# A change to a kernel

A Trainium2 kernel in raw Bass. Each change is traced through the code before it is run; then its result is given, and at the end why.

## The inputs

From the reference program:

~~~python
D_MODEL = 1024
BATCH = 1
SEQ = 256
DEPTH = 2
CHUNK = 64
N_MIXERS = 2
N_SSD_LAYERS = (DEPTH + 1) // 2
N_ATTN_LAYERS = DEPTH // 2
EPS = 1e-6
SSD_EXPAND = 2
SSD_D_INNER = SSD_EXPAND * D_MODEL
SSD_HEAD_DIM = 64
SSD_HEADS = SSD_D_INNER // SSD_HEAD_DIM
SSD_GROUPS = 4
SSD_HEADS_PER_GROUP = SSD_HEADS // SSD_GROUPS
SSD_STATE = 128
SSD_CONV = 4
SSD_CONV_CH = SSD_D_INNER + 2 * SSD_GROUPS * SSD_STATE
SSD_IN = SSD_D_INNER + SSD_CONV_CH + SSD_HEADS
ATTN_HEADS = 8
ATTN_HEAD_DIM = D_MODEL // ATTN_HEADS // 2
ATTN_V_DIM = 2 * ATTN_HEAD_DIM
ATTN_IN = 3 * D_MODEL
ROPE_THETA = 500000.0
ROPE_DIM = ATTN_HEAD_DIM // 4
Q_BLOCK = 128
D_FF = 2816
FFN_CONV = 3
N_A = DEPTH // 2
N_B = DEPTH - N_A
MEM_LEN = 256
MEM_HEADS = 4
MEM_HEAD_DIM = D_MODEL // 8
MEM_WIDTH = MEM_HEADS * MEM_HEAD_DIM
CONV_DIM = D_MODEL
CONV_WIDTH = 3
FOX_HEADS = 8
FOX_HEAD_DIM = D_MODEL // FOX_HEADS
FOX_WIDTH = FOX_HEADS * FOX_HEAD_DIM
D_FF_2 = ((8 * D_MODEL // 3 + 255) // 256) * 256
def setup_inputs(seed=0):
    out = dict(first_inputs(seed))
    for name, value in second_inputs(seed + 1).items():
        if name != "x":
            out[name + "_2"] = value
    return out
def setup_inputs(seed=0):
    import zlib
    import numpy as np
    out = dict(_drawn_inputs(seed))
    spreads = {}
    factors = {'ssd_conv_b': 2.775,
     'attn_q_norm_g': 2.885,
     'attn_k_norm_g': 2.957,
     'attn_lk1': 3.189,
     'attn_lk2': 5.004,
     'attn_subln_g': 3.048,
     'ffn_conv_b': 3.653,
     'ffn_norm_2': 4.304,
     'mix_norm_2': 2.909,
     'mem_norm_2': 8.0,
     'kv_norm_2': 8.0,
     'final_norm_2': 2.731}
    for name, (base, spread) in spreads.items():
        noise = np.random.default_rng([zlib.crc32(name.encode()), seed]).standard_normal(out[name].shape)
        drawn = base * np.exp(spread * noise) if base else spread * noise
        out[name] = __import__('jax').numpy.asarray(drawn.astype(out[name].dtype))
    for name, factor in factors.items():
        out[name] = (out[name] * factor).astype(out[name].dtype)
    return out
~~~

## The kernel

This version passes the check below. Parts that the changes do not touch are left out, as marked.

~~~python
import math
from contextlib import ExitStack, contextmanager
import numpy as np
import concourse.bass as bass
from concourse import mybir
F32 = mybir.dt.float32
F32R = mybir.dt.float32r
I32 = mybir.dt.int32
ACT = mybir.ActivationFunctionType
ALU = mybir.AluOpType
AX_X = mybir.AxisListType.X
P = 128
T = 256
TH = T // P
D = 1024
DK = D // P
EPS = 1e-6
RING = 3
SSD_ORDER = [("xbc", j) for j in (8, 9, 10, 11, 0, 1)] + [("z", 0), ("xbc", 2), ("xbc", 3), ("z", 1), ("xbc", 4), ("xbc", 5),
             ("z", 2), ("xbc", 6), ("xbc", 7), ("z", 3)]
GATE_PARTS = (6, 7, 7, 7, 5)
# ... lines 22 to 27 left out
KV_PARTS = (4, 3) * 8
# ... lines 29 to 32 left out
JOINT_UPS = (3, 3, 2, 2, 2, 2, 2, 2, 2, 2, 2)
# ... lines 34 to 37 left out
SSD_INNER, SSD_GROUPS, SSD_STATE, SSD_HEADS, SSD_HD, SSD_TAPS = 2048, 4, 128, 32, 64, 4
# ... lines 39 to 43 left out
SSD_XBC = SSD_INNER + 2 * SSD_GROUPS * SSD_STATE
FF = 2816
FT = FF // P
FU = FT // 2
ATT_HEADS, ATT_HD = 8, 64
# ... lines 49 to 55 left out
VALUE_COLUMNS = (10, 12, 14)
# ... lines 57 to 59 left out
        self.sem, self.n, self.step, self.loop, self.per = sem, start, step, None, 0
    def value(self, ahead=0):
        v = (self.n + ahead) * self.step
        return v if self.loop is None else v + self.loop * (self.per * self.step)
    def plus(self):
        self.n += 1
        return self.step
    def next(self, n=1):
        self.n += n
        return self.value()
# ... lines 70 to 74 left out
        self.eng, self.sem, self.all = eng, sem, {}
# ... lines 76 to 146 left out
def build_program(nc, A, out):
    with ExitStack() as ctx:
# ... lines 149 to 155 left out
        raw = sb("raw_weights", [P, RING, 2048])
        w_hi = sb("weights_hi", [P, RING, 2048], F32R)
        w_lo = sb("weights_lo", [P, RING, 2048], F32R)
# ... lines 159 to 162 left out
        h_hi, h_lo = h[:, :, 0, :], h[:, :, 1, :]
# ... lines 164 to 186 left out
        S = sb("scratch", [P, 7168])
# ... lines 188 to 196 left out
        ps = ctx.enter_context(nc.psum_tensor("ps", [P, 8, 512], F32))
# ... lines 198 to 229 left out
        v_last = proj[:, 8:16, :].rearrange("p (a k) t -> p a (k t)", a=TH)
# ... lines 231 to 256 left out
        def bank(b, n=2):
# ... lines 258 to 267 left out
        def vcol(name, i):
            return vec[:, bass.ds(COL[name] + i, 1)]
# ... lines 270 to 466 left out
        def _(pe):
# ... lines 468 to 531 left out
            def up_unit(first=False, ks=range(DK), b=None, reused=True, split=True, by_token=False, freed=None):
# ... lines 533 to 541 left out
                for k in ks:
                    if first:
                        pe.wait_ge(h_ready.sem, h_ready.next())
                    for a in range(2):
                        o = ps[:, 4 + s if b is None else b, a * T:(a + 1) * T]
                        if by_token:
# ... lines 548 to 551 left out
                            last = mm(o, h_lo[:, k, tok], wh[:, k, :], start=False, stop=(k == DK - 1),
                                      skip_group_check=True)
# ... lines 554 to 563 left out
            def wide_unit(b, first=False, ks=range(DK), reused=False):
                s = slot[0]
                if ks[0] == 0:
                    pe.wait_ge(lo_split.sem, lo_split.next())
                    if reused:
                        pe.wait_ge(evacuated.sem, evacuated.value(-1))
                    evacuated.n += 1
                wh = w_hi[:, s, :].rearrange("p (k n) -> p k n", k=DK)
                wl = w_lo[:, s, :].rearrange("p (k n) -> p k n", k=DK)
                for k in ks:
                    if first:
                        pe.wait_ge(h_ready.sem, h_ready.next())
                    for a in range(2):
                        mm(ps[:, b + a, :], wh[:, k, a * P:(a + 1) * P], h[:, k, :, :].rearrange("p c t -> p (c t)"),
                           start=(k == 0), stop=False, skip_group_check=True)
                        last = mm(ps[:, b + a, 0:T], wl[:, k, a * P:(a + 1) * P], h_hi[:, k, :],
                                  start=False, stop=(k == DK - 1), skip_group_check=True)
                if ks[-1] == DK - 1:
                    last.then_inc(su_done.sem, su_done.plus())
                    slot[0] = (s + 1) % RING
# ... lines 584 to 588 left out
            def down_unit(first=False, last=False, ms=range(DK), begin=True, end=True):
                s = slot[0]
                if begin:
                    pe.wait_ge(lo_split.sem, lo_split.next())
# ... lines 593 to 595 left out
                for m in ms:
                    o = ps[:, m // 2, (m % 2) * T:(m % 2 + 1) * T]
                    for k in range(2):
                        hi, lo = wh[:, k, m * P:(m + 1) * P], wl[:, k, m * P:(m + 1) * P]
                        mm(o, hi, act_hi[:, s, k, :], start=(first and k == 0 and m % 2 == 0), stop=False,
                           skip_group_check=True)
# ... lines 602 to 629 left out
            def ups(n):
                up_unit(first=True)
                second_up()
                more_ups(n - 2)
            def downs(n):
                down_unit(first=True)
                trips = (n - 2) // RING if n >= 2 + 2 * RING else 0
                if trips:
                    with c.repeat(trips, {lo_split: RING, hid_ready: RING, su_done: RING}):
                        for _ in range(RING):
                            down_unit()
                for _ in range(n - 2 - RING * trips):
                    down_unit()
                down_unit(last=True)
            def ffn(stats=True, third=lambda: None, before_last_bank=None):
                wide_unit(4, first=True)
                if stats:
                    wide_unit(6, ks=range(DK // 2))
                    norm_sum(b=FFN_STAT)
                    wide_unit(6, ks=range(DK // 2, DK))
                else:
                    turn_small(FOX_HEADS, FFN_STAT)
                    wide_unit(6)
                wide_unit(0)
                third()
                wide_unit(6, reused=True)
                pe.wait_ge(evacuated.sem, evacuated.value(-1))
                if before_last_bank:
                    down_unit(first=True, ms=range(DK - 2), end=False)
                    before_last_bank()
                    down_unit(first=True, ms=range(DK - 2, DK), begin=False)
                else:
                    down_unit(first=True)
                with c.repeat(FU - 4, {lo_split: 3, evacuated: 2, su_done: 3, hid_ready: 1}):
                    wide_unit(4, reused=True)
                    wide_unit(6, reused=True)
                    down_unit()
                for _ in range(2):
                    wide_unit(4, reused=True)
                    wide_unit(6, reused=True)
                down_unit()
                down_unit()
                down_unit(last=True)
# ... lines 673 to 703 left out
            def small_product(n):
# ... lines 705 to 710 left out
                last.then_inc(small_done.sem, small_done.plus())
# ... lines 712 to 741 left out
            def state_out(g, b):
                pe.wait_ge(state_ready.sem, state_ready.next())
# ... lines 744 to 758 stand in the diff
                        mm(o[:, P:T], x_tok[g % 2][1][:, h, :], m[:, P:T], start=False, stop=True,
                           skip_group_check=True)
                        last = mm(o[:, 0:P], x_tok[g % 2][0][:, h, :], m[:, 0:P], start=False, stop=True,
                                  skip_group_check=True)
                    last.then_inc(y_done.sem, y_done.plus())
                def parts(t, halfway=lambda: None):
                    if t < len(GATE_PARTS):
                        part = sum(GATE_PARTS[:t])
                        for k in range(part, part + GATE_PARTS[t]):
                            if k == part + GATE_PARTS[t] // 2:
# ... lines 769 to 790 left out
                    last.then_inc(group_sum.sem, group_sum.plus())
                for t in range(SSD_STEPS):
# ... lines 793 to 798 stand in the diff
                        pe.wait_ge(in_ready.sem, in_ready.next(2))
                        turn_x(g + 1, 0, 6)
# ... lines 801 to 888 left out
            pe.wait_ge(half_split.sem, half_split.next())
            up_unit(first=True, ks=range(DK // 2), split=False)
            pe.wait_ge(lo_split.sem, lo_split.next())
            up_unit(first=True, ks=range(DK // 2, DK))
# ... lines 893 to 904 stand in the diff
            small_product(SSD_HEADS)
            more_ups(2)
            turn_small(SSD_HEADS, total=ssd_small_sum)
            up_unit()
# ... lines 909 to 954 left out
            def diff_step(t):
                part = sum(KV_PARTS[:t])
# ... lines 957 to 973 left out
            ffn()
# ... lines 975 to 982 left out
                down_unit(last=(j == 3))
# ... lines 984 to 992 stand in the diff
                mm(ps[0:8, b, 0:P], log_f[:, 0, :], upper[:], start=True, stop=True)
# ... lines 994 to 997 left out
                mm(ps[:, b, T + 8:T + 16], upper[:], log_f[:, 1, :], start=False,
                   stop=True).then_inc(cum_f_done.sem, cum_f_done.plus())
            def gate_sums_read():
                pe.wait_ge(cum_f_read.sem, cum_f_read.next())
            ffn(stats=False, third=gate_sums, before_last_bank=gate_sums_read)
            up_unit(first=True, b=JOINT_UP_BANKS[0], reused=False)
            second_up(b=JOINT_UP_BANKS[1])
            up_unit(b=JOINT_UP_BANKS[2], reused=False)
            pe.wait_ge(evacuated.sem, evacuated.value(-1))
            def query_parts(t):
                part = sum(JOINT_UPS[:t])
                for k in range(part, part + JOINT_UPS[t]):
                    up_unit(ks=range(k % DK, k % DK + 1), b=JOINT_UP_BANKS[3 + k // DK])
# ... lines 1011 to 1037 left out
        def _(act):
# ... lines 1039 to 1060 left out
            h_hi_made = c("h_hi_made")
            half_made = c("half_made")
            half_sin = c("half_sin")
            hi_split = c("hi_split")
            hidden_ready = c("hidden_ready")
            in_ready = c("in_ready")
            small_done = c("small_done")
# ... lines 1068 to 1124 left out
            def split(s):
                act.wait_ge(landed[s].sem, landed[s].next())
                f(w_hi[:, s, :], raw[:, s, :], ACT.Copy).then_inc(hi_split.sem, hi_split.plus())
            def split_next(trips=1):
                if unit[0] + RING < UNITS:
                    split(slot[0])
                unit[0] += trips
                slot[0] = (slot[0] + 1) % RING
# ... lines 1133 to 1141 left out
            def units(n, work=lambda j, s: None, j0=0, late=lambda j, s: None, **extra):
                trips = n // RING if n >= 2 * RING else 0
                if trips:
                    with c.repeat(trips, per_trip(**{k: RING * v for k, v in extra.items()})) as i:
                        for j in range(RING):
                            act.wait_ge(su_done.sem, su_done.next())
                            s = slot[0]
                            work(i * RING + (j0 + j), s)
                            split_next(trips)
                            late(i * RING + (j0 + j), s)
                for j in range(j0 + trips * RING, j0 + n):
                    one_unit(work, j, late)
# ... lines 1154 to 1166 left out
            def skip(j, s):
                act.wait_ge(evacuated.sem, evacuated.next())
            def logs_and_exps():
                nc.scalar.preload_act_table_set("natural_log_exp_and_others")
            def inverse_root(dst, src, scale):
                f(dst, src, ACT.Ln, bias=eps_col, scale=scale).then_inc(step.sem, step.plus())
# ... lines 1173 to 1177 left out
            def copy_low(w, b):
                f(f_in[:, w, :, :], low_part(b), ACT.Copy).then_inc(low_copied.sem, low_copied.plus())
            def norm(gain, g0, again=False, h=True, stats=True, renew=True, src=x, sq=squares, ahead=False,
                     wide=True, columns=None):
                for b in range(4):
                    if not again:
                        act.wait_ge(x_ready.sem, x_ready.next())
                    for k in (2 * b, 2 * b + 1):
                        if h:
                            f(h_hi[:, k, :], src[:, k, :], ACT.Copy,
                              scale=vcol(gain, g0 + k)).then_inc(h_hi_made.sem, h_hi_made.plus())
                if stats:
                    f(sq, src[:], ACT.Square).then_inc(squares_made.sem, squares_made.plus())
                if renew is True:
                    split_next()
                elif renew:
                    renew()
                if ahead:
                    act.wait_ge(su_done.sem, su_done.next())
                    if wide:
                        copy_low(0, 4)
                    split_next()
                if stats:
                    logs_and_exps()
                    act.wait_ge(stat_done.sem, stat_done.next())
                    inverse_root(rstd[:], ps[:, FFN_STAT if ahead else STAT, 0:T], 1.0 / D).then_inc(rstd_ready.sem, rstd_ready.plus())
                    if columns:
                        root_columns(columns)
            def feed(src, j, s):
                f(act_hi[:, s, :, :], src[:, 2 * j:2 * j + 2, :],
                  ACT.Copy).then_inc(act_hi_made.sem, act_hi_made.plus())
            def downs(n, src, order=None, ready=lambda j: None, fed=0, split_ahead=False):
# ... lines 1210 to 1215 left out
                for j in range(n - 1):
                    act.wait_ge(su_done.sem, su_done.next())
                    if split_ahead:
                        split_next()
                    if j + RING < n:
                        give(j + RING)
                    if not split_ahead:
                        split_next()
            def ffn(conv=None, ahead=True):
                def tap_and_bias(w, tile):
                    columns()
                    for a in range(2):
                        last = f(f_out[:, w, a, :], f_in[:, w, a, :], ACT.Identity,
                                 scale=vcol("ffn_conv_w", conv * 6 * FT + 4 * FT + a + tile),
                                 bias=vcol("ffn_conv_b", conv * 2 * FT + a + tile))
                    last.then_inc(conv_base.sem, conv_base.plus())
                wide = conv is None
                def gate(j, b=4, renewed=False):
                    if not renewed:
                        act.wait_ge(su_done.sem, su_done.next())
                        if wide:
                            copy_low(0, b)
                    act.wait_ge(evacuated.sem, evacuated.next())
                    if conv is None:
                        f(f_out[:, 0, :, :], f_in[:, 0, :, :], ACT.Silu).then_inc(gate_act.sem, gate_act.plus())
                    else:
                        tap_and_bias(0, j * 2)
                    if not renewed:
                        split_next()
# ... lines 1245 to 1255 left out
                def give(s):
                    act.wait_ge(hidden_ready.sem, hidden_ready.next())
                    f(act_hi[:, s, :, :], hidden, ACT.Copy).then_inc(act_hi_made.sem, act_hi_made.plus())
                extra = dict(evacuated=2, gate_act=1, hidden_ready=1, act_hi_made=1)
                if wide:
                    extra.update(low_copied=2)
                if conv is not None:
                    extra.update(conv_base=2, gate_ready=1)
                def trip(j, s, b=4):
                    gate(j, b)
                    up(j)
                    act.wait_ge(su_done.sem, su_done.next())
                    give(s)
                    split_next()
                gate(0, renewed=ahead)
                up(0)
                give((first + 1) % RING)
                trip(1, (first + 1) % RING, 0)
                u0 = unit[0]
                with c.repeat(FU - 5, per_trip(**extra)) as i:
                    trip(i + 2, (first + 1) % RING)
                unit[0] = u0 + 3 * (FU - 5)
                trip(FU - 3, first)
                for j in (FU - 2, FU - 1):
                    gate(j)
# ... lines 1281 to 1285 left out
            def softmax_attention(kinds, between=lambda n: None):
# ... lines 1287 to 1303 left out
                def copy_turned(n):
# ... lines 1305 to 1307 left out
                    f(probs_t[n % 2][:, 0:nk], ps[:, turned_bank(kind), 0:nk],
                      ACT.Copy).then_inc(probs_copied.sem, probs_copied.plus())
                def copy_out(n):
                    kind, h, _ = steps[n]
                    act.wait_ge(out_done.sem, out_done.next())
                    f(proj[:, attention(kind)[2] + h, :], ps[:, 7, 0:T], ACT.Copy).then_inc(out_read.sem, out_read.plus())
# ... lines 1314 to 1326 left out
            def softplus(sp=sp):
# ... lines 1328 to 1331 left out
                f(sp[2], sp[1], ACT.Exp, scale=-1.0).then_inc(sp_exp.sem, sp_exp.plus())
                act.wait_ge(sp_one.sem, sp_one.next())
                f(sp[4], sp[3], ACT.Ln).then_inc(sp_ln.sem, sp_ln.plus())
            def small_weights():
                act.wait_ge(small_landed.sem, small_landed.next())
                f(small_hi[:], small_raw[:], ACT.Copy).then_inc(small_hi_made.sem, small_hi_made.plus())
# ... lines 1338 to 1348 left out
            def conv_xbc(j, s):
# ... lines 1350 to 1354 left out
                for a in range(2):
                    last = f(o[:, a, :], conv_in[:, a, :], ACT.Identity,
                             scale=vcol("ssd_conv_w", j * 2 + (3 * SSD_XBC // P + a)),
                             bias=vcol("ssd_conv_b", j * 2 + a))
                last.then_inc(conv_base.sem, conv_base.plus())
            def silu_xbc(j, s):
# ... lines 1361 to 1369 stand in the diff
                    f(x[:, 2 * b:2 * b + 2, :], bank(b), ACT.Copy).then_inc(x_ready.sem, 1)
                act.wait_ge(x_ready.sem, x_ready.next())
                for k in (2 * b, 2 * b + 1):
                    f(h_hi[:, k, :], x[:, k, :], ACT.Copy,
                      scale=vcol("norm_mix_g", k)).then_inc(h_hi_made.sem, h_hi_made.plus())
# ... lines 1375 to 1377 left out
            split_half(0).then_inc(half_made.sem, half_made.plus())
            act.wait_ge(setup_read.sem, 1)
            take_input(0)
            take_input(1)
            act.wait_ge(landed[0].sem, landed[0].next())
# ... lines 1383 to 1389 stand in the diff
            act.wait_ge(stat_done.sem, stat_done.next())
            inverse_root(rstd[:], ps[:, STAT, 0:T], 1.0 / D).then_inc(rstd_ready.sem, rstd_ready.plus())
# ... lines 1392 to 1408 left out
            def take_x(g, a, b):
                act.wait_ge(turned.sem, TURNED_BEFORE_X + 2 * g + a + 1)
                f(flat(x_tok[g % 2][a]), ps[:, b, :], ACT.Copy).then_inc(x_taken.sem, x_taken.plus())
            def state_copy(g, b):
                act.wait_ge(state_done.sem, state_done.next())
                f(state[g % 2], ps[:, b, :], ACT.Copy).then_inc(state_ready.sem, state_ready.plus())
# ... lines 1415 to 1448 left out
            def group_root(g):
                rs = group_rs[g % 3]
                act.wait_ge(group_sum.sem, group_sum.next())
                f(rs, ps[:, 5, 0:T], ACT.Ln, bias=eps_col,
                  scale=1.0 / (SSD_INNER // SSD_GROUPS)).then_inc(step.sem, step.plus())
# ... lines 1454 to 1535 left out
            half_h_read = c("half_h_read")
            act.wait_ge(half_h_read.sem, half_h_read.next())
            for k in range(DK):
                if k == DK // 2:
                    act.wait_ge(su_done.sem, su_done.next())
                f(h_hi[:, k, :], mem_raw[:, k, :], ACT.Copy,
                  scale=vcol("mem_norm_2", k)).then_inc(h_hi_made.sem, h_hi_made.plus())
# ... lines 1543 to 1547 left out
            heads_out, out_slot = proj[:, 24:32, :], (slot[0] + 8) % RING
# ... lines 1549 to 1599 left out
            units(4, late=feed_convolved, evacuated=1)
            downs(4, gated_out, ready=convolved, fed=RING)
            norm("ffn_norm_2", DK, ahead=True)
            ffn()
            act.wait_ge(small_free.sem, small_free.next())
            w_small_f = A["w_kvf_2"].rearrange("(k p) n -> p k n", p=P)[:, :, 2 * D:]
            act.dma_start(small_raw[:, :, 0:FOX_HEADS], w_small_f).then_inc(sem("small_landed"), 16)
            norm("kv_norm_2", 0, columns=VALUE_COLUMNS[2])
# ... lines 1608 to 1616 stand in the diff
            act.wait_ge(cum_f_read.sem, cum_f_read.next())
            act.dma_start(key_store, neg_cum[0:FOX_HEADS, :]).then_inc(keys_stored.sem, keys_stored.plus())
            one_unit(late=skip)
            act.wait_ge(keys_stored.sem, keys_stored.value())
# ... lines 1621 to 1623 left out
            one_unit(late=skip)
# ... lines 1625 to 1650 left out
            for b in range(2):
                f(out_tok[:, 1, 512 * b:512 * b + 512], ps[:, 2 * b + 1, :], ACT.Copy,
                  scale=cols[:, 9:10]).then_inc(second_ready.sem, second_ready.plus())
        @block.vector
        def _(dve):
            v = nc.vector
            tt, stt, ts = v.tensor_tensor, v.scalar_tensor_tensor, v.tensor_scalar
# ... lines 1658 to 1686 left out
            h_hi_made = c("h_hi_made")
            h_ready = c("h_ready")
            half_made = c("half_made")
            half_split = c("half_split")
            half_sin = c("half_sin")
            hi_split = c("hi_split")
# ... lines 1693 to 1697 left out
            lo_split = c("lo_split")
            low_copied = c("low_copied")
            log_f_ready = c("log_f_ready")
            mask_ready = c("mask_ready")
# ... lines 1702 to 1746 left out
            def f32(ap):
                return ap.bitcast(F32)
# ... lines 1749 to 1757 left out
            def split(s):
                dve.wait_ge(hi_split.sem, hi_split.next())
                tt(w_lo[:, s, :], raw[:, s, :], f32(w_hi[:, s, :]),
                   ALU.subtract).then_inc(lo_split.sem, lo_split.plus())
            def split_next(trips=1):
                if unit[0] + RING < UNITS:
                    split(slot[0])
                unit[0] += trips
                slot[0] = (slot[0] + 1) % RING
# ... lines 1767 to 1772 left out
            def units(n, work, j0=0, **extra):
                trips = n // RING if n >= 2 * RING else 0
                if trips:
                    with c.repeat(trips, per_trip(**{k: RING * m for k, m in extra.items()})) as i:
                        for j in range(RING):
                            dve.wait_ge(su_done.sem, su_done.next())
                            work(i * RING + (j0 + j), slot[0])
                            split_next(trips)
                for j in range(j0 + trips * RING, j0 + n):
                    one_unit(work, j)
# ... lines 1783 to 1798 left out
            def scale(w):
# ... lines 1800 to 1806 left out
            def by_token(dst, b, at):
                tt(dst, bank(b), each(cols[:, at:at + 2], T), ALU.mult).then_inc(evacuated.sem, evacuated.plus())
# ... lines 1809 to 1813 left out
            def residual(scale=1.0):
                def take(b):
                    dve.wait_ge(bank_summed.sem, bank_summed.next())
                    t = x[:, 2 * b:2 * b + 2, :]
                    stt(t, bank(b), scale, t, ALU.mult, ALU.add).then_inc(x_ready.sem, x_ready.plus())
# ... lines 1819 to 1825 left out
            def norm(gain, g0, take=None, stats=True, renew=True, src=x, sq=squares, total=partial,
                     ahead=False, wide=True):
                for b in range(5):
                    if take and b < 4:
                        take(b)
                    for k in (2 * b - 2, 2 * b - 1):
                        if gain and k >= 0:
                            dve.wait_ge(h_hi_made.sem, h_hi_made.next())
                            stt(h_lo[:, k, :], src[:, k, :], vcol(gain, g0 + k), f32(h_hi[:, k, :]),
                                ALU.mult, ALU.subtract).then_inc(h_ready.sem, h_ready.plus())
                if take and renew is True:
                    split_next()
                if stats:
                    dve.wait_ge(squares_made.sem, squares_made.next())
                    add_chunks(sq, total)
                if renew is True:
                    split_next()
                elif renew:
                    renew()
                if ahead:
                    dve.wait_ge(su_done.sem, su_done.next())
                    if wide:
                        merge(0, 4)
                    split_next()
                if stats:
                    dve.wait_ge(rstd_ready.sem, rstd_ready.next())
            def feed(src, j, s):
                dve.wait_ge(act_hi_made.sem, act_hi_made.next())
                tt(act_lo[:, s, :, :], src[:, 2 * j:2 * j + 2, :], f32(act_hi[:, s, :, :]),
                   ALU.subtract).then_inc(hid_ready.sem, hid_ready.plus())
            def downs(n, src, order=None, prepare=lambda j: None, behind=False, fed=0, split_ahead=False):
# ... lines 1857 to 1864 left out
                for j in range(n - 1):
                    dve.wait_ge(su_done.sem, su_done.next())
                    if split_ahead and j < n - 2:
                        split_next()
                    if j + RING < n:
                        give(j + RING)
                    if not split_ahead and j < n - 2:
                        split_next()
            def ffn(conv=None, ahead=True, third=lambda: None):
                first = (slot[0] - ahead) % RING
                def taps(w, tile):
                    dve.wait_ge(conv_base.sem, conv_base.next())
                    for d in (1, 2):
                        for a in range(2):
# ... lines 1879 to 1881 left out
                            ins = stt(o, f_in[:, w, a, 0:T - d],
                                      vcol("ffn_conv_w", conv * 6 * FT + (2 - d) * 2 * FT + a + tile), o,
# ... lines 1884 to 1887 left out
                wide = conv is None
# ... lines 1889 to 1897 left out
                def gate(j, b=4, renewed=False):
                    taken(0, b, renewed)
                    if conv is not None:
                        taps(0, j * 2).then_inc(gate_ready.sem, gate_ready.plus())
                    if not renewed:
                        split_next()
# ... lines 1904 to 1915 left out
                def give(s):
                    dve.wait_ge(act_hi_made.sem, act_hi_made.next())
                    tt(act_lo[:, s, :, :], hidden, f32(act_hi[:, s, :, :]),
                       ALU.subtract).then_inc(hid_ready.sem, hid_ready.plus())
                extra = dict(evacuated=2, gate_act=1, hidden_ready=1, act_hi_made=1, hid_ready=1)
                if conv is None:
# ... lines 1922 to 1924 left out
                def trip(j, s, banks, between=lambda: None):
                    gate(j, banks[0])
                    between()
                    up(j, banks[1])
                    dve.wait_ge(su_done.sem, su_done.next())
                    give(s)
                    split_next()
                even, odd = ((4, 6), (4, 6)) if wide else ((4, 5), (6, 7))
                gate(0, renewed=ahead)
                up(0, even[1])
                give((first + 1) % RING)
                trip(1, (first + 1) % RING, (0, 6) if wide else odd, third)
                u0, twice = unit[0], (FU - 5) // 2
                with c.repeat(twice, {t: 2 * n for t, n in per_trip(**extra).items()}) as i:
                    trip(i * 2 + 2, (first + 1) % RING, even)
                    trip(i * 2 + 3, (first + 1) % RING, odd)
                unit[0] = u0 + 6 * twice
                trip(FU - 3, first, even)
                for j, banks in ((FU - 2, odd), (FU - 1, even)):
                    gate(j, banks[0])
                    up(j, banks[1])
# ... lines 1946 to 1953 left out
            def norm_small(n, total=small_sum):
                dve.wait_ge(small_done.sem, small_done.next())
# ... lines 1956 to 1987 left out
            def small_weights(n):
                dve.wait_ge(small_hi_made.sem, small_hi_made.next())
                tt(small_lo[:, :, 0:n], small_raw[:, :, 0:n], f32(small_hi[:, :, 0:n]),
                                         ALU.subtract).then_inc(small_ready.sem, small_ready.plus())
# ... lines 1992 to 2042 left out
            def first_low(k):
# ... lines 2044 to 2052 stand in the diff
                dve.wait_ge(turned.sem, turned.next())
                v.tensor_copy(x[:, 2 * b:2 * b + 2, :], bank(b)).then_inc(x_ready.sem, x_ready.plus())
            x_ready.n += 2
            dve.wait_ge(setup_read.sem, setup_read.value())
            dve.wait_ge(half_made.sem, half_made.next())
            split_half(0).then_inc(half_split.sem, half_split.plus())
            for k in range(DK // 2):
                first_low(k)
            dve.wait_ge(hi_split.sem, hi_split.next())
# ... lines 2062 to 2068 stand in the diff
            turned.n += 2
            dve.wait_ge(turned.sem, turned.next(2))
# ... lines 2071 to 2112 left out
            def decay_columns():
# ... lines 2114 to 2118 left out
                tt(dec, ps[:, STAT, 64:96], a_cs[:, 0:32], ALU.subtract).then_inc(decay_in.sem, decay_in.plus())
                dve.wait_ge(dt_logs.sem, dt_logs.next())
                tt(neg_acs, dt_log, a_cs, ALU.subtract).then_inc(step.sem, step.plus())
# ... lines 2122 to 2196 left out
            def gate(p):
                if p % 2 == 0:
                    dve.wait_ge(z_ready.sem, z_ready.next())
                dve.wait_ge(y_read.sem, y_read.value())
                t = proj[:, 16 + p, :]
                tt(t, t, proj[:, p, :], ALU.mult).then_inc(gated.sem, gated.plus())
# ... lines 2203 to 2270 left out
            stt(ang, turns, -TWO_PI_HI, ang, ALU.mult, ALU.add).then_inc(step.sem, step.plus())
            dve.wait_ge(step.sem, step.value())
            stt(ang, turns, -TWO_PI_LO, ang, ALU.mult, ALU.add).then_inc(step.sem, step.plus())
# ... lines 2274 to 2284 left out
            def finish_tables():
# ... lines 2286 to 2290 left out
                tt(lam_col, cols[:, 5:6], cols[:, 4:5], ALU.subtract).then_inc(step.sem, step.plus())
                dve.wait_ge(step.sem, step.value())
                ts(lam_col, lam_col, -LAMBDA_INIT, None, ALU.add).then_inc(step.sem, step.plus())
                ts(subln_col, vcol("attn_subln_g", 0), 1.0 - LAMBDA_INIT, None, ALU.mult).then_inc(step.sem, step.plus())
# ... lines 2295 to 2299 left out
            def rotate_pair(j, parts=range(3)):
                t = proj[:, 2 * j:2 * j + 2, :]
                if 0 in parts:
                    dve.wait_ge(qk_normed.sem, j + 1)
                    if j:
                        dve.wait_ge(qk_rotated.sem, qk_rotated.value())
                    tt(qk_a, t, rows(cos[:], 2), ALU.mult).then_inc(step.sem, step.plus())
                if 1 in parts:
                    dve.wait_ge(qk_swapped[j % 2].sem, qk_swapped[j % 2].next(4))
                    tt(qk_b, qk_swap[j % 2], rows(sin[:], 2), ALU.mult).then_inc(step.sem, step.plus())
                if 2 in parts:
                    dve.wait_ge(step.sem, step.value())
                    tt(t, qk_a, qk_b, ALU.add).then_inc(qk_rotated.sem, qk_rotated.plus())
            for n in range(3, 11):
# ... lines 2314 to 2316 left out
                else:
                    if n == 8:
                        dve.wait_ge(columns_ready.sem, columns_ready.next())
                    by_token(v_tok[:, :, T * (n - 8):T * (n - 7)], 4 + slot[0], VALUE_COLUMNS[0])
                if n == 3:
# ... lines 2322 to 2331 stand in the diff
                stt(h_lo[:, k, :], mem_raw[:, k, :], vcol("mem_norm_2", k), f32(h_hi[:, k, :]),
                    ALU.mult, ALU.subtract).then_inc(h_ready.sem, h_ready.plus())
            split_next()
            def to_memory(j, s):
# ... lines 2336 to 2339 left out
                else:
                    by_token(mem_v[:, l, :, T * (i - 2):T * (i - 1)], 5 - j % 2, VALUE_COLUMNS[1])
            heads_out, out_slot = proj[:, 24:32, :], (slot[0] + 8) % RING
            def norm_heads(i):
                dve.wait_ge(o_rstd.sem, o_rstd.next())
                o = proj[:, 24 + 2 * i:26 + 2 * i, :]
                stt(o, o, subln_col, o_rs[i], ALU.mult, ALU.mult).then_inc(source_ready.sem, source_ready.plus())
# ... lines 2347 to 2400 left out
            norm("ffn_norm_2", DK, residual(), ahead=True)
            ffn()
            norm("kv_norm_2", 0, residual(0.5))
# ... lines 2404 to 2413 stand in the diff
                dve.wait_ge(cum_f_done.sem, cum_f_done.next())
                v.tensor_copy(cum_f, ps[:, FFN_STAT, T:T + 16].rearrange("p (a h) -> p a h", a=TH))
                ts(neg_cum[0:FOX_HEADS, :], ps[0:FOX_HEADS, FFN_STAT, 0:T], -1.0, None,
                   ALU.mult).then_inc(cum_f_read.sem, cum_f_read.plus())
            ffn(ahead=False, third=read_gate_sums)
            norm("mix_norm_2", DK, residual(0.5))
            memory_queries = queries_to_proj(24, JOINT_UP_BANKS)
            last_queries = queries_to_proj(16, JOINT_UP_BANKS[2:])
            units(2, memory_queries, evacuated=1)
            mixed, out_slot = proj[:, 28:40, :], (slot[0] + 1) % RING
# ... lines 2424 to 2484 left out
~~~

## The check

Each version is built for the chip and then run in the instruction-level simulator with its race detector on. The run must end, and the outputs must be finite and agree with the reference within bounds. A version can fail by a data race, a semaphore race, a deadlock, NaN or inf, wrong values, a read of memory that it has not written, or a refusal by the build. The simulator fills memory that was never written with NaN and refuses most reads of bytes that still belong to an earlier tile. The race detector takes semaphore waits and drains, with what follows from them, as order. Queue order serves between TensorE's matmuls and transposes, except in the row-tile case below; on another engine it does not order a compute instruction's write after an earlier compute instruction's read, whatever the distance. It also counts as data races, when nothing orders them, two engines on one PSUM bank and 32-partition quadrant, reads included; two matmuls from different row tiles of one tiling mode into one bank and quadrant; and two Pool instructions in which different Q7 cores both read or both write the same 16 partitions, the cores being counted from each operand's start partition. A wait on an engine's compute instruction covers its earlier compute instructions. Most reads of SBUF or PSUM bytes last written under another tensor's name are refused, padding included.

## Change 1, to the kernel above

~~~diff
--- before.py
+++ after.py
@@ -744,15 +744,17 @@
                 mm(ps[:, b, :], proj[:, 36 + g, P:T], state[g % 2], start=True,
                    stop=True).then_inc(state_read.sem, state_read.plus())
             def ssd_pairs():
-                def heads_out(p):
+                def turn_y_off(p):
                     g = p // 4
-                    pe.wait_ge(mask_ready.sem, mask_ready.next())
                     if p % 4 == 0:
                         pe.wait_ge(y_off_ready.sem, y_off_ready.next())
                     if y_read.due():
                         pe.wait_ge(y_read.sem, y_read.value())
                     mm(ps[:, y_bank(p), P:T], y_off[g % 2][:, p % 4 * P:p % 4 * P + P], ident[:],
-                       start=True, stop=False, skip_group_check=True)
+                       start=True, stop=False, is_transpose=True, skip_group_check=True)
+                def heads_out(p):
+                    g = p // 4
+                    pe.wait_ge(mask_ready.sem, mask_ready.next())
                     for q in range(2):
                         h, m = (2 * p + q) % 8, seg[p % 4][:, q, :]
                         o = ps[64 * q:64 * q + 64, y_bank(p), :]
@@ -793,6 +795,8 @@
                     g = t // 2
                     if t == 0:
                         pe.wait_ge(evacuated.sem, evacuated.value(-1))
+                    turn_y_off(2 * t)
+                    turn_y_off(2 * t + 1)
                     heads_out(2 * t)
                     heads_out(2 * t + 1)
                     if t % 2 == 0 and g + 1 < SSD_GROUPS:
@@ -893,12 +897,14 @@
             pe.wait_ge(pool_made.sem, pool_made.next(POOL_MADE))
             pe.wait_ge(first_staged.sem, first_staged.next(LOADED_FIRST - 1))
             turn_tiles(2, [vrows[:, 0:P]])
-            up_unit(ks=range(DK // 2), reused=False)
+            pe.wait_ge(half_split.sem, half_split.next())
+            up_unit(ks=range(DK // 2), split=False)
             norm_sum()
             pe.wait_ge(staged.sem, staged.next(LOADED_LATER))
             turn_tiles(0, [vrows[:, b * P:(b + 1) * P] for b in range(1, VBLOCKS)])
             mm(ps[:, 1, 0:1], freq_row, ones[0:1, 0:1], start=True,
                stop=True).then_inc(freq_done.sem, freq_done.plus())
+            pe.wait_ge(lo_split.sem, lo_split.next())
             up_unit(ks=range(DK // 2, DK))
             more_ups(2)
             pe.wait_ge(setup_read.sem, setup_read.next(2))
@@ -984,9 +990,11 @@
             ffn()
             up_unit(first=True)
             second_up(columns=True)
-            for n in range(2, 8):
+            for n in range(2, 7):
                 up_unit(by_token=(n >= 4))
             small_product(FOX_HEADS)
+            up_unit(by_token=True, ks=range(DK // 2), freed=c("half_h_read"))
+            up_unit(by_token=True, ks=range(DK // 2, DK))
             def gate_sums():
                 b = FFN_STAT
                 pe.wait_ge(log_f_ready.sem, log_f_ready.next())
@@ -1361,9 +1369,9 @@
                 o = last_conv_out if j == LATE_XBC[-1] else conv_out
                 act.wait_ge(conv_done.sem, conv_done.next())
                 f(proj[:, bass.ds(j * 2 + 16, 2), :], o, ACT.Silu).then_inc(in_ready.sem, in_ready.plus())
-            def split_half(part):
+            def split_half(part, s=0):
                 half = slice(1024 * part, 1024 * part + 1024)
-                return f(w_hi[:, 0, half], raw[:, 0, half], ACT.Copy)
+                return f(w_hi[:, s, half], raw[:, s, half], ACT.Copy)
             def take_input(b):
                 if b >= 2:
                     act.wait_ge(turned.sem, b + 2)
@@ -1383,7 +1391,9 @@
             split_half(1).then_inc(hi_split.sem, hi_split.plus())
             take_input(2)
             take_input(3)
-            split(1)
+            act.wait_ge(landed[1].sem, landed[1].next())
+            split_half(0, 1).then_inc(half_made.sem, half_made.plus())
+            split_half(1, 1).then_inc(hi_split.sem, hi_split.plus())
             f(squares, x[:], ACT.Square).then_inc(squares_made.sem, squares_made.plus())
             split(2)
             small_weights()
@@ -1608,9 +1618,15 @@
             act.wait_ge(small_landed.sem, small_landed.next())
             f(small_hi[:, :, 0:FOX_HEADS], small_raw[:, :, 0:FOX_HEADS],
               ACT.Copy).then_inc(small_hi_made.sem, small_hi_made.plus())
-            units(8, late=skip, evacuated=1)
-            act.wait_ge(small_done.sem, small_done.next(2))
-            norm("ffn_norm_2", 2 * DK, again=True, stats=False, renew=None)
+            units(7, late=skip, evacuated=1)
+            act.wait_ge(half_h_read.sem, half_h_read.next())
+            for k in range(DK):
+                if k == DK // 2:
+                    act.wait_ge(su_done.sem, su_done.next())
+                f(h_hi[:, k, :], x[:, k, :], ACT.Copy,
+                  scale=vcol("ffn_norm_2", 2 * DK + k)).then_inc(h_hi_made.sem, h_hi_made.plus())
+            split_next()
+            skip(7, 0)
             softplus()
             ffn(ahead=False)
             norm("mix_norm_2", DK)
@@ -2044,9 +2060,9 @@
                 dve.wait_ge(h_hi_made.sem, h_hi_made.next())
                 stt(h_lo[:, k, :], x[:, k, :], vcol("norm_mix_g", k), f32(h_hi[:, k, :]),
                     ALU.mult, ALU.subtract).then_inc(h_ready.sem, h_ready.plus())
-            def split_half(part):
+            def split_half(part, s=0):
                 half = slice(1024 * part, 1024 * part + 1024)
-                return tt(w_lo[:, 0, half], raw[:, 0, half], f32(w_hi[:, 0, half]), ALU.subtract)
+                return tt(w_lo[:, s, half], raw[:, s, half], f32(w_hi[:, s, half]), ALU.subtract)
             dve.wait_ge(turned.sem, turned.next())
             v.tensor_copy(vec[:, 0:FIRST_GAINS], ps[:, 4, 0:FIRST_GAINS]).then_inc(setup_read.sem, setup_read.plus())
             for b in range(2):
@@ -2062,7 +2078,10 @@
             split_half(1).then_inc(lo_split.sem, lo_split.plus())
             for k in range(DK // 2, DK):
                 first_low(k)
-            split(1)
+            dve.wait_ge(half_made.sem, half_made.next())
+            split_half(0, 1).then_inc(half_split.sem, half_split.plus())
+            dve.wait_ge(hi_split.sem, hi_split.next())
+            split_half(1, 1).then_inc(lo_split.sem, lo_split.plus())
             dve.wait_ge(squares_made.sem, squares_made.next())
             add_chunks(squares, partial)
             split(2)
@@ -2322,10 +2341,11 @@
                     finish_tables()
                 norm_pair(n - 3)
                 split_next()
-                if n >= 4:
+                if 4 <= n < 10:
                     rotate_pair(n - 4)
             for k in range(DK):
                 if k == DK // 2:
+                    rotate_pair(6)
                     dve.wait_ge(su_done.sem, su_done.next())
                     by_token(v_tok[:, :, T * 3:T * 4], 4 + slot[0], VALUE_COLUMNS[0])
                 dve.wait_ge(h_hi_made.sem, h_hi_made.next())
@@ -2404,10 +2424,17 @@
             small_weights(FOX_HEADS)
             units(4, to_proj(0), evacuated=1)
             dve.wait_ge(columns_ready.sem, columns_ready.next())
-            for j in range(4):
+            for j in range(3):
                 one_unit(lambda j, s: by_token(v_last[:, :, T * j:T * (j + 1)], 4 + s, VALUE_COLUMNS[2]), j)
             norm_small(FOX_HEADS)
-            norm("ffn_norm_2", 2 * DK, stats=False, renew=None)
+            for k in range(DK):
+                if k == DK // 2:
+                    dve.wait_ge(su_done.sem, su_done.next())
+                    by_token(v_last[:, :, T * 3:T * 4], 4 + slot[0], VALUE_COLUMNS[2])
+                dve.wait_ge(h_hi_made.sem, h_hi_made.next())
+                stt(h_lo[:, k, :], x[:, k, :], vcol("ffn_norm_2", 2 * DK + k), f32(h_hi[:, k, :]),
+                    ALU.mult, ALU.subtract).then_inc(h_ready.sem, h_ready.plus())
+            split_next()
             softplus(True, gate_bias, FOX_HEADS, FFN_STAT)
             ts(log_f, sp[7][:, :, 0:FOX_HEADS], -1.0, None, ALU.mult).then_inc(log_f_ready.sem, log_f_ready.plus())
             def read_gate_sums():
~~~

### Trace

1. Hunks in diff order.
   - PE `ssd_pairs`: the `y_off` product moves to `turn_y_off` and gains `is_transpose=True`. Both calls of a step precede both `heads_out` calls. Touched: `y_bank(p)`, `mask_ready`, `y_off_ready`, `y_read`.
   - PE start: unit 1 waits `half_split`, then `lo_split`, for its two halves.
   - PE kv stage: `small_product` moves ahead of unit 7, which is split into two k halves with `half_h_read`.
   - ACT: `split_half` gains `s`, and slot 1 is split in halves.
   - ACT kv stage: seven units, `half_h_read`, eight `h_hi` writes, `su_done` at k=4. The `small_done` wait goes.
   - DVE: `split_half` gains `s`, and slot 1 is split in halves.
   - DVE attention: `rotate_pair(6)` moves from n=10 to k=4 of the memory norm.
   - DVE kv stage: three value units, `norm_small`, then eight `h_lo` writes with unit 7's evacuation at k=4.

2. `y_off` transpose. Does a transpose leave a base that the later `start=False` products can add to? The Trainium skill's PSUM page says a 1- or 2-byte transpose does not set `has_written`, while an fp32 transpose does. The bank is F32, so columns P:T have their bits set and later products add. The dtype declarations of `y_off` and `ident` are left out.

3. Order inside the pair step. For t=0, the order is turn(0), turn(1), heads(0), heads(1). Could turn(1) clear the bits of turn(0)? Only if `y_bank(0)` equals `y_bank(1)`. `y_bank` and `due()` are left out, so no failure can be shown. `y_off_ready` is taken once per g at p%4==0, as before. `mask_ready` is still taken once before each p's `seg` read. The transpose reads no `seg`.

4. First units. ACT waits `landed[1]`, writes columns 0:1024 with `half_made`, then 1024:2048 with `hi_split`. DVE matches with `half_made.next()`, `half_split`, `hi_split.next()`, `lo_split`. PE takes `half_split` second, `split=False` leaves the ordinary wait out, and `lo_split` is taken before k=4. With k as the outer index and 256 columns each, k 0..3 is bytes 0:4096, exactly the first half. Unit 1 used one `lo_split` before and uses one now. Dropping `reused=False` is a question: the body at the left-out lines decides what that wait is. In the same place unit 0 is issued with `split=False` and default `reused`, so the handling cannot be settled further from print.

5. `rotate_pair(6)`. For n=4..9 pairs 0..5 are rotated, and pair 6 comes at k=4. `norm_pair(7)` at n=10 precedes it. Pair 6 uses `qk_swap[0]`, and pair 7 uses `qk_swap[1]`, so the two swap buffers differ. No PE wait before unit 11's end is seen to depend on pair 6. This closes on the printed lines.

6. h halves at the kv stage. PE issues `small_product`, then k 0..3 of unit 7 with `freed`. ACT waits `half_h_read` before writing `h_hi` 0..3, and DVE's `h_lo` writes follow `h_hi_made`. ACT takes `su_done` before k=4, and DVE does too. `small_product` reads all of h but precedes the freed half on the PE, whose matmuls complete in program order. So h is not overwritten early.

7. Counts there. ACT: seven `su_done` in `units(7)` plus one is eight. `skip` takes eight `evacuated`. DVE: 4+3+1 `su_done`, eight evacuations, and one `small_done` in `norm_small`. Eight `h_ready` feed `wide_unit(4, first=True)`. No count is short.

8. PSUM after the change. Before, all eight units were evacuated by DVE before its `norm` raised the first `h_ready`, and this covered the banks of the next product. Now DVE runs k=0..3 with four `h_ready` increments, and only at k=4 does it run `by_token(v_last[:, :, T * 3:T * 4], 4 + slot[0], ...)`, the read of unit 7's bank. PE's next product is `wide_unit(4, first=True)`. Its waits are `lo_split` and, per k, `h_ready`; `reused` is False, so it takes no `evacuated` wait. At k=0 it writes `ps[:, 4, :]` and `ps[:, 5, :]`.

9. Does `lo_split` cover unit 7's evacuation? The wide unit is three places after kv unit 5, and its split is made by DVE's `split_next` following unit 5. That precedes unit 7's evacuation. It does not cover it. Queue order holds PE behind its own unit 7, but says nothing of DVE's read.

10. Which bank holds unit 7? Slots advance once per unit, mod 3. SSD projections: 5120/256 = 20 units, with 16 in `SSD_ORDER` and 32 parts = 4 more. SSD downs: 8. FFN: 22+11 = 33. Attention therefore starts at 61 mod 3 = 1, and its unit 11 lies in slot 0, bank 4. The first memory unit uses bank `5 - 0` = 5, apart from it, which agrees. Memory keys and values take 8, the head downs 4, FFN 33. That gives 61+12+8+4+33 = 118, slot 1. The convolution layer is partly left out. An FFN 33 comes first; then three 1024-wide projections (12), two memory queries, two memory downs and four downs make 20, then FFN 33: 204, slot 0. Kv unit 7 is then slot 1, bank 5. With 8 projection units in place of 12 the slot is 0, bank 4. Either count lands inside the pair 4, 5. Only slot 2 would escape, and no natural count gives it.

11. Consequence. PE starts k=0 of the wide unit as soon as `h_ready` for k=0 arrives. DVE still has three `h_lo` writes before it reads the bank. PE's start=True write into the bank is unordered against DVE's later read, and the value columns would be damaged too. The attention-stage twin is different: its next unit takes one other bank.

12. Forecast. No counting fault and no deadlock is expected. The first failure should be PE's write of bank 4 or 5 against DVE's unordered read of kv unit 7. The remaining doubt is the slot count through left-out lines, and the left-out `y_bank`.

Verdict before the run: it fails with a data race (chance of passing: 27 in 100).

### Result

The version failed with a data race.

~~~text
PsumBankConflict: PSUM bank conflict (core 0): DVE READ(ps) and the earlier PE WRITE(ps) both use PSUM bank 5, partitions 0-31, and nothing orders them: the earlier instruction is PE instruction #9876 and engine DVE is only synchronized with PE instructions through #9860.
Prior Instruction I-8785 :  PE Matmult out=[dt.float32@ps_set+2560:[[4096, 128], [1, 256]]] in=[dt.float32r@normed_set+1536:[[4096, 128], [1, 256]], dt.float32r@weights_lo_set+4992:[[6144, 128], [1, 128]]] start_tensor_calc=False stop_tensor_calc=False tile_size=(128, 128) tile_position=(0, 0) 
Current Instruction I-15650 : DVE TensorTensor wait:S[su_done]>=205 out=[dt.float32@proj_set+2816:[[10240, 128], [1024, 2], [1, 256]]] in=[dt.float32@ps_set+2560:[[4096, 128], [1, 512]], dt.float32@columns_set+14:[[64, 128], [1, 2], [0, 256]]] op=AluOpType.mult  update:S[evacuated]++1
~~~

## Trying a fix

Steps 8 to 11 found this. `ps_set+2560` is bank 5. The PE write is `wide_unit(4, first=True)`, a=1, k=3, from slot 2; the DVE read is kv unit 7's `by_token`. PE must await all evacuations before that product.

~~~diff
--- before.py
+++ after.py
@@ -1008,4 +1008,5 @@
             def gate_sums_read():
                 pe.wait_ge(cum_f_read.sem, cum_f_read.next())
+            pe.wait_ge(evacuated.sem, evacuated.value())
             ffn(stats=False, third=gate_sums, before_last_bank=gate_sums_read)
             up_unit(first=True, b=JOINT_UP_BANKS[0], reused=False)
~~~

The wait orders unit 7's read before either bank is written. DVE reaches that read from unit 7's `su_done` and four `h_hi` writes released by `half_h_read`, none needing the wide product, so no cycle forms. `wide_unit`'s bookkeeping indicates that PE's `n` counts issued units, making `value()` all of them; the left-out part of `up_unit` likely agrees. An upward offset there would deadlock, and a later fault may still be hidden, but both seem less likely than a pass. Chance of passing: 85 in 100.

The patched version passed the check.

The run confirms that the added wait orders unit 7's read before the first wide product, without deadlock; it was not run on a chip. The patch cures the fault and keeps the split of unit 7. It gives up overlap of that product's first k steps with the read. Of those evacuations only unit 7's read was still unordered; the first `h_ready` covered the earlier ones. The forecast's view of `up_unit`'s count leaned on left-out lines. No other printed place needs mending.

## Why change 1 failed

The checker's rule decides: two engines on one PSUM bank and quadrant need an order. In the passing kernel all eight evacuations preceded `norm`, so the first `h_ready` covered them.

A chip could be harmed: the Trainium skill's PSUM page says such overlap raises `PSUM_COLLISION` with wrong reads, and an early PE write would also destroy the values.

The trace in hindsight. Steps 8 and 9 decided it, and they hold. The result settles step 10's doubt as slot 1, bank 5. Its total rested on left-out lines: 204 and eight kv units give 212 units through the last one, while the message waits for `su_done` 205, which the printed lines do not reconcile. Only the slot is confirmed. Steps 3 and 4 left `y_bank`, `due()` and the default `reused` open; the patched version keeps those lines, so the checker did not object to them.

To carry over. When the evacuation of a product's last unit moves between the pieces of the next operand, check whether the next product's early pieces write that unit's bank. A wait on the first pieces does not cover what their producer does after them.
